# A change to a kernel

A Trainium2 kernel in Tile. Each change is traced through the code before it is run; then its result is given, and at the end why.

## The inputs

From the reference program:

~~~python
D_MODEL = 1024
BATCH = 1
SEQ = 1024
DEPTH = 2
MEM_TOKENS = 256
N_MIXERS = 2
MIX_WIDTH = 2 * D_MODEL
XATTN_WIDTH = MIX_WIDTH // 4
TOKEN_WIDTH = MIX_WIDTH - XATTN_WIDTH
XATTN_HEADS = 4
XATTN_HEAD_DIM = XATTN_WIDTH // XATTN_HEADS
S5_GROUP = 16
S5_STATE = 64
S5_GROUPS = TOKEN_WIDTH // S5_GROUP
GDN_HEAD_DIM = 128
GDN_V_HEADS = TOKEN_WIDTH // GDN_HEAD_DIM
GDN_QK_HEADS = GDN_V_HEADS // 2
GDN_QK_WIDTH = GDN_QK_HEADS * GDN_HEAD_DIM
CONV_WIDTH = 4
CHUNK = 64
NORM_EPS = 1e-6
S5_IN = 2 * TOKEN_WIDTH + 2 * XATTN_WIDTH
GDN_IN = 2 * GDN_QK_WIDTH + TOKEN_WIDTH + 2 * GDN_V_HEADS + TOKEN_WIDTH + 2 * XATTN_WIDTH
kernel_name = "hybrid_s5_gdn_xattn_trunk"
_first_inputs = setup_inputs
_narrow_inputs = setup_inputs
~~~

The reference program's inputs, by name, type and shape:

~~~text
x: float32 [1, 1024, 1024]
mem: float32 [1, 256, 1024]
norm_w: float32 [2, 1024]
w_out: float32 [2, 2048, 1024]
mem_norm_w: float32 [2, 1024]
w_mem_kv: float32 [2, 1024, 1024]
s5_w_in: float32 [1, 1024, 4096]
s5_lambda_re: float32 [1, 96, 64]
s5_lambda_im: float32 [1, 96, 64]
s5_log_step: float32 [1, 96]
s5_b_re: float32 [1, 96, 64, 16]
s5_b_im: float32 [1, 96, 64, 16]
s5_c_re: float32 [1, 96, 16, 64]
s5_c_im: float32 [1, 96, 16, 64]
s5_d: float32 [1, 1536]
s5_w_glu: float32 [1, 1536, 1536]
s5_b_glu: float32 [1, 1536]
gdn_w_in: float32 [1, 1024, 5656]
gdn_conv_w: float32 [1, 4, 3072]
gdn_a_log: float32 [1, 12]
gdn_dt_bias: float32 [1, 12]
gdn_norm_w: float32 [1, 128]
final_norm_w: float32 [1024]
~~~

## The kernel

This version passes the check below. Parts that the changes do not touch are left out, as marked.

~~~python
import math
from contextlib import ExitStack
from functools import partial
import concourse.bass as bass
import concourse.tile as tile
from concourse import mybir
from concourse._compat import with_exitstack
from concourse.masks import make_identity
F32 = mybir.dt.float32
F32R = mybir.dt.float32r
I32 = mybir.dt.int32
AF = mybir.ActivationFunctionType
ALU = mybir.AluOpType
MUL, ADD, SUB = ALU.mult, ALU.add, ALU.subtract
AX = mybir.AxisListType.X
PSUM = bass.MemoryType.PSUM
DRAM = bass.MemoryType.DRAM
MAGIC = 12582912.0
EPS = 1e-6
L = 1024
KD = 8
TAU = 8
NG = 96
class Kern:
    def __init__(self, tc, A, out):
        self.tc, self.nc, self.A, self.out = tc, tc.nc, A, out
        self.v, self.act, self.pe, self.pool = self.nc.vector, self.nc.scalar, self.nc.tensor, self.nc.gpsimd
        self.n = 0
    def tl(self, pool, shape, name, dt=F32, bufs=None):
        kw = {"bufs": bufs} if bufs else {}
        return pool.tile(list(shape), dt, name=name, tag=name, **kw)
    def once(self, pool, shape, name, dt=F32):
        self.n += 1
        return pool.tile(list(shape), dt, name=f"{name}_{self.n}", bufs=1)
    def dma(self, out, in_):
        self.nc.sync.dma_start(out=out, in_=in_)
    def tt(self, out, a, b, op, eng=None):
        (eng or self.v).tensor_tensor(out=out, in0=a, in1=b, op=op)
    def ts(self, out, a, s1, op0, s2=None, op1=None, eng=None):
        if op1 is None:
            (eng or self.v).tensor_scalar(out=out, in0=a, scalar1=s1, scalar2=None, op0=op0)
        else:
            (eng or self.v).tensor_scalar(out=out, in0=a, scalar1=s1, scalar2=s2, op0=op0, op1=op1)
    def stt(self, out, a, s, b, op0, op1):
        self.v.scalar_tensor_tensor(out=out, in0=a, scalar=s, in1=b, op0=op0, op1=op1)
    def split(self, src, hi, lo, eng=None):
        self.act.copy(hi, src)
        self.tt(lo, src, hi.bitcast(F32), SUB, eng)
# ... lines 49 to 56 left out
        for _ in range(3):
# ... lines 58 to 62 left out
    def mm3(self, ps, w, r, start, stop):
        (wh, wl), (rh, rl) = w, r
        mm = self.pe.matmul
        mm(ps, lhsT=wh, rhs=rh, start=start, stop=False)
        mm(ps, lhsT=wh, rhs=rl, start=False, stop=False)
        mm(ps, lhsT=wl, rhs=rh, start=False, stop=stop)
    def weight(self, src, cols=128, nk=8):
        raw = self.ring.tile([128, nk, cols], F32, name="wraw", tag="wraw")
        hi = self.ring.tile([128, nk, cols], F32R, name="whi", tag="whi")
        lo = self.ring.tile([128, nk, cols], F32R, name="wlo", tag="wlo")
        with self.tc.high_priority(offset=self.ahead):
            self.nc.scalar.dma_start(out=raw, in_=src)
            self.split(raw, hi, lo, self.wlo_eng)
        return hi, lo
    def project(self, pieces, rhs, n=512, m=128):
        at = (lambda c, k, s: rhs[k][c][:, s]) if isinstance(rhs, list) else (lambda c, k, s: rhs[c][:, k, s])
        toks = rhs[0][0].shape[1] if isinstance(rhs, list) else rhs[0].shape[2]
        nh = toks // n
        ps = [self.pp.tile([128, n], F32, name="pp", tag="pp") for _ in range(nh)]
        K = sum(p.shape[1] for p in pieces)
        k = 0
        for p in pieces:
            hi, lo = self.weight(p, cols=p.shape[2], nk=p.shape[1])
            for j in range(p.shape[1]):
                for h in range(nh):
                    s = slice(h * n, h * n + n)
                    self.mm3(ps[h][0:m], (hi[:, j], lo[:, j]), (at(0, k, s), at(1, k, s)),
                             k == 0, k == K - 1)
                k += 1
        return ps
    def constants(self, cp):
        v = self.v
        self.ident = self.once(cp, (128, 128), "ident")
        make_identity(self.nc, self.ident)
        self.ones = self.once(cp, (128, 128), "ones")
        v.memset(self.ones, 1.0)
        for nm, shape in (("nw", (128, 2, 8)), ("mnw", (128, 2, 8)), ("fnw", (128, 8)),
                          ("s5_d", (128, 12)), ("b_glu", (128, 12)), ("conv_w", (128, 24, 4)),
                          ("gnw", (128, 1))):
            t = self.once(cp, shape, nm)
            self.dma(t, self.A[nm])
            setattr(self, nm, t)
    def square_sum(self, wp, acc, x, first, bufs=2, eng=None):
        if first:
            self.act.activation(acc, x, AF.Square)
            return
        sq = self.tl(wp, x.shape, "sq", bufs=bufs)
        if eng is not None:
            self.tt(sq, x, x, MUL, eng)
        else:
            self.act.activation(sq, x, AF.Square)
        self.tt(acc, acc, sq, ADD)
    def rstd_cols(self, wp, acc, nch, name):
        nt = acc.shape[1] // 128
        ss = self.pa.tile([128, 512], F32, name="ps_a", tag="ps_a")
        for t in range(nt):
            self.pe.matmul(ss[:, t:t + 1], lhsT=acc[:, 128 * t:128 * t + 128], rhs=self.ones[:, 0:1],
                           start=True, stop=True)
        var = self.tl(wp, (128, nt), name + "v", bufs=1)
        self.ts(var, ss[:, 0:nt], 1.0 / nch, MUL, EPS, ADD)
        return self.rsqrt(wp, var, (128, nt), name)
    def on_partitions(self, wp, cols, name):
        out = []
        nt = cols.shape[1]
        for t0 in range(0, nt, 4):
            n = min(4, nt - t0)
            rb = self.pa.tile([128, 512], F32, name="ps_a", tag="ps_a")
            for t in range(n):
                dg = self.tl(wp, (128, 128), name + "dg", bufs=2)
                self.ts(dg, self.ident, cols[:, t0 + t:t0 + t + 1], MUL)
                self.pe.matmul(rb[:, 128 * t:128 * t + 128], lhsT=self.ones, rhs=dg, start=True, stop=True)
            out.append(rb[:, 0:128 * n])
        return out
    def rows_to(self, dst, halves):
        o = 0
        for r in halves:
            self.act.copy(dst[:, o:o + r.shape[1]], r)
            o += r.shape[1]
    def weighted(self, x, w, hi, lo):
        self.act.activation(hi, x, AF.Copy, scale=w)
        self.stt(lo, x, w, hi.bitcast(F32), MUL, SUB)
    def memory(self, wp):
        mt = self.once(wp, (128, 8, 256), "memT")
        acc = self.once(wp, (128, 256), "macc")
        for k in range(8):
            self.dma(mt[:, k], self.A["memT"][k])
            self.square_sum(wp, acc, mt[:, k], k == 0)
        mcol = self.rstd_cols(wp, acc, 1024, "mn")
        mrow = self.once(wp, (128, 256), "mrow")
        self.rows_to(mrow, self.on_partitions(wp, mcol, "mn"))
        for layer in range(2):
# ... lines 154 to 156 left out
            for ct in range(8):
                ps, = self.project([self.A["w_kv"][layer, ct]], (hh, hl), n=256)
                t = self.tl(wp, (128, 256), "kvt", bufs=2)
                self.tt(t, ps, mrow, MUL)
                if ct >= 4:
                    pt = self.pa.tile([128, 512], F32, name="ps_a", tag="ps_a")
# ... lines 163 to 166 left out
                self.dma(self.kvd[layer][ct], t)
    def scaled(self, out, ps, rb, fn=None):
        n = ps[0].shape[1]
        for i, p in enumerate(ps):
            s = slice(n * i, n * i + n)
            with self.tc.high_priority(offset=self.ahead):
                self.tt(out[:, s], p, rb[:, s], MUL)
        if fn is not None:
            self.act.activation(out, out, fn)
    def attention_inputs(self, h, wq, wg, rhs, wp):
        for w, dst, fn in ((wq, self.qx[h], None), (wg, self.gx[h], AF.Silu)):
            t = self.tl(wp, (128, L), "pj")
            self.scaled(t, self.project([w], rhs), rhs[2], fn)
            self.dma(dst, t)
    def attention(self, layer, h, half, ap, dst):
        scale = 128 ** -0.5
        hs = slice(512 * half, 512 * half + 512)
        kv = []
        for o in (0, 4):
            raw = self.tl(ap, (128, 256), f"kvr{o}")
            self.dma(raw, self.kvd[layer][o + h])
            kv.append([self.tl(ap, (128, 256), f"kv{o}{i}", F32R) for i in "hl"])
            self.split(raw, *kv[-1])
        (kh, kl), (vh, vl) = kv
        q, sg = self.tl(ap, (128, 512), "q"), self.tl(ap, (128, 512), "sg")
        self.dma(q, self.qx[h][:, hs])
        self.dma(sg, self.gx[h][:, hs])
        qh, ql = self.tl(ap, (128, 512), "qh", F32R), self.tl(ap, (128, 512), "ql", F32R)
        self.split(q, qh, ql)
        pr = self.tl(ap, (128, 4, 256), "pr")
        mx, sm = self.tl(ap, (128, 4), "mx"), self.tl(ap, (128, 4), "sm")
        for t2 in range(2):
            sc = self.pa.tile([128, 2, 256], F32, name="ps_a", tag="ps_a")
            for j in range(2):
                t = 2 * t2 + j
                s = slice(128 * t, 128 * t + 128)
                self.mm3(sc[:, j], (qh[:, s], ql[:, s]), (kh, kl), True, True)
            m = mx[:, 2 * t2:2 * t2 + 2]
            self.v.tensor_reduce(out=m, in_=sc, axis=AX, op=ALU.max)
            self.ts(m, m, -scale, MUL)
            for j in range(2):
                t = 2 * t2 + j
                self.act.activation(pr[:, t], sc[:, j], AF.Exp, bias=mx[:, t:t + 1], scale=scale,
                                    accum_out=sm[:, t:t + 1])
        self.v.reciprocal(out=sm, in_=sm)
        for t in range(4):
            self.ts(pr[:, t], pr[:, t], sm[:, t:t + 1], MUL)
        ph, pl = self.tl(ap, (128, 2, 512), "ph", F32R), self.tl(ap, (128, 2, 512), "pl", F32R)
        for b in range(2):
            pt = self.pa.tile([128, 512], F32, name="ps_a", tag="ps_a")
            for t in range(4):
                self.pe.transpose(pt[:, 128 * t:128 * t + 128], pr[:, t, 128 * b:128 * b + 128], self.ident)
            self.act.copy(ph[:, b], pt)
            self.tt(pl[:, b], pt, ph[:, b].bitcast(F32), SUB)
        po = self.pa.tile([128, 512], F32, name="ps_a", tag="ps_a")
        for b in range(2):
            d = slice(128 * b, 128 * b + 128)
            self.mm3(po, (vh[:, d], vl[:, d]), (ph[:, b], pl[:, b]), b == 0, b == 1)
        yx = self.tl(ap, (128, 512), "yx")
        self.tt(yx, po, sg, MUL)
        self.dma(dst[:, hs], yx)
    def s5_parameters(self, pool, tmp):
        nc, v, tt, ts, stt, A = self.nc, self.v, self.tt, self.ts, self.stt, self.A
        f = math.factorial
        def T(shape=(128, NG), dt=F32):
            return self.once(tmp, shape, "s5t", dt)
        def P(name, shape=(128, NG)):
            t = self.once(pool, shape, "s5" + name)
            setattr(self, "s5" + name, t)
            return t
# ... lines 237 to 308 left out
        BR, BI, CR, CI = P("BR", (128, NG, 8)), P("BI", (128, NG, 8)), P("CR", (128, NG, 9)), P("CI", (128, NG, 9))
# ... lines 310 to 353 left out
    def s5_groups(self, ct, wp):
        nc, v, act, pe, tt, ts = self.nc, self.v, self.act, self.pe, self.tt, self.ts
        pl = self.pool
        ud, yd = self.ud[ct], self.yd[ct]
        def T(name, shape, bufs=None):
            return self.tl(wp, shape, name, F32, bufs)
        def PA():
            return self.pa.tile([128, 4, 128], F32, name="ps_a", tag="ps_a")
        U = T("U", (128, 8, 128))
# ... lines 363 to 366 left out
        M = self.s5M[ct % 2]
# ... lines 368 to 371 left out
        for hf in range(2):
# ... lines 373 to 375 left out
        for t, src in ((y, yd), (u, ud)):
            self.dma(t.rearrange("c (t k) -> c t k", t=TAU), src.rearrange("t c k -> c t k"))
        self.stt(y, u, self.s5_d[:, ct:ct + 1], y, MUL, ADD)
        act.activation(y, y, AF.Gelu_apprx_tanh)
        self.dma(self.gy[ct], y)
    def s5_maps(self, ct, hf, wp, bcs8, ks):
        nc, v, act, pe, tt, ts = self.nc, self.v, self.act, self.pe, self.tt, self.ts
        pl = self.pool
        def T(name, shape, bufs=None):
            return self.tl(wp, shape, name, F32, bufs)
        def PA():
            return self.pa.tile([128, 4, 128], F32, name="ps_a", tag="ps_a")
        if True:
# ... lines 389 to 392 left out
            def bc(t):
                return t[:, ga:gb].unsqueeze(2).broadcast_to([128, 4, 16])
# ... lines 395 to 400 left out
            def pw(t, k):
                return t[:, ga:gb].unsqueeze(3).broadcast_to([128, 4, k, 16])
            def mt(t, k):
                return t.unsqueeze(2).broadcast_to([128, 4, k, 16])
# ... lines 405 to 424 left out
            def gf(t):
                return t[:, ga:gb].unsqueeze(2).broadcast_to([128, 4, 128])
# ... lines 427 to 434 left out
            SC = 6.283184
# ... lines 436 to 438 left out
    def s5_scan(self, ct, hf, wp, U, M, ys, ei, er, wb, wc):
        v, act, pe, tt = self.v, self.act, self.pe, self.tt
        ga = 8 * ct + 4 * hf
        def T(name, shape, bufs=None):
            return self.tl(wp, shape, name, F32, bufs)
        def PA():
            return self.pa.tile([128, 4, 128], F32, name="ps_a", tag="ps_a")
        if True:
# ... lines 447 to 463 left out
            S = T("vs", (128, 4, 128))
# ... lines 465 to 474 left out
    def hidden(self, hp):
        return (self.once(hp, (128, KD, L), "hh", F32R), self.once(hp, (128, KD, L), "hl", F32R),
                self.once(hp, (128, L), "hr"))
    def layer1(self):
        tc, A = self.tc, self.A
        P = partial(tc.tile_pool, reuse_waits="tile")
        with P(name="h1", bufs=1) as hp:
            h = self.hidden(hp)
            with P(name="s5p", bufs=1, side="right") as sp:
                with P(name="s5tmp", bufs=1, side="right") as tmp, P(name="mem", bufs=1, side="right") as mp:
                    with P(name="ld1", bufs=1, side="right") as wp:
                        acc = self.once(wp, (128, L), "acc")
                        for k in range(KD):
                            x = self.tl(wp, (128, L), "x", bufs=4)
                            self.dma(x, A["xT"][k])
                            self.weighted(x, self.nw[:, 0, k:k + 1], h[0][:, k], h[1][:, k])
                            self.square_sum(wp, acc, x, k == 0, eng=self.pool if k in (3, 5, 7) else None)
                        col = self.rstd_cols(wp, acc, 1024, "n1")
                        self.rows_to(h[2], self.on_partitions(wp, col, "n1"))
                        for i in range(2):
# ... lines 495 to 498 left out
                    self.s5_parameters(sp, tmp)
                with P(name="s5w", bufs=2, side="right") as wp:
                    for i in range(24):
                        if 2 <= i < 12:
                            self.s5_input(i, h, wp)
                        elif i >= 12:
                            t = self.tl(wp, (128, L), "pj")
                            self.scaled(t, self.project([A["s5_w_in"][i]], h), h[2], AF.Silu)
                            self.dma(self.gate[i - 12], t)
                        if i in self.s5_at:
                            self.s5_groups(self.s5_at.index(i), wp)
                    for hd in range(4):
                        self.attention_inputs(hd, A["s5_w_in"][24 + hd], A["s5_w_in"][28 + hd], h, wp)
        with P(name="y1", bufs=1) as yp, P(name="glu", bufs=2, side="right") as wp, \
                P(name="at1", bufs=1, side="right") as ap:
            yh, yl = self.once(yp, (128, 12, L), "yh", F32R), self.once(yp, (128, 12, L), "yl", F32R)
            for k in range(12):
                t = self.tl(wp, (128, L), "yr")
                self.nc.scalar.dma_start(out=t, in_=self.gy[k])
                self.split(t, yh[:, k], yl[:, k])
            for ct in range(12):
                w = A["w_glu"][ct]
                ps = self.project([w[:, 0:6], w[:, 6:12]], (yh, yl))
                y, g = self.tl(wp, (128, L), "ye"), self.tl(wp, (128, L), "ge")
                self.dma(y, self.gy[ct])
                self.dma(g, self.gate[ct])
                self.tt(y, y, g, MUL, self.pool)
                for j, p in enumerate(ps):
                    s = slice(512 * j, 512 * j + 512)
                    sg = self.tl(wp, (128, 512), "sig")
                    self.act.activation(sg, p, AF.Sigmoid, bias=self.b_glu[:, ct:ct + 1])
                    self.tt(y[:, s], y[:, s], sg, MUL)
                self.dma(self.yT[ct], y)
                if ct < 8:
                    self.attention(0, ct // 2, ct % 2, ap, self.yT[12 + ct // 2])
        st2 = ExitStack()
        hp = st2.enter_context(P(name="h2", bufs=1))
        h = self.hidden(hp)
        with P(name="yo", bufs=1, side="right") as yp, P(name="x1", bufs=1, side="right") as xp:
            acc = self.once(xp, (128, L), "acc")
            nat = lambda t: t.rearrange("p (k t) -> p t k", t=TAU)
            per = lambda t: t.rearrange("p (t k) -> p t k", t=4)
            for half in range(2):
                hs, ts_ = slice(512 * half, 512 * half + 512), slice(4 * half, 4 * half + 4)
                y = self.half_tiles(yp, 512, lambda i: 2 if i < 7 else 1)
                for i, k in enumerate([12, 13, 14, 15] + list(range(12))):
                    t = self.tl(xp, (128, 512), "yr", bufs=3)
                    self.nc.scalar.dma_start(out=t, in_=self.yT[k, :, hs])
                    self.split(t, y[i][0], y[i][1])
                for ct in range(KD):
                    w = A["w_out"][0, ct]
                    x = self.tl(xp, (128, 512), "xr", bufs=2)
                    self.dma(x, A["xT"][ct][:, hs])
                    p, = self.project([w[:, 0:8], w[:, 8:16]], y)
                    self.tt(x, p, x, ADD)
                    self.dma(self.x1[ct][:, hs], x)
                    hi, lo = (nat(t[:, ct])[:, ts_] for t in h[0:2])
                    w = self.nw[:, 1, ct:ct + 1]
                    self.act.activation(hi, per(x), AF.Copy, scale=w)
                    self.stt(lo, per(x), w, hi.bitcast(F32), MUL, SUB)
                    av = nat(acc)[:, ts_]
                    if ct == 0:
                        self.act.activation(av, per(x), AF.Square)
                    else:
                        sq = self.tl(xp, (128, 512), "sq", bufs=2)
                        self.act.activation(sq, x, AF.Square)
                        self.tt(av, av, per(sq), ADD)
            col = self.rstd_cols(xp, acc, 1024, "n2")
            self.rows_to(h[2], self.on_partitions(xp, col, "n2"))
        return st2, h
    def half_tiles(self, yp, n, bufs):
        return [[self.tl(yp, (128, n), f"o{c}{i}", F32R, bufs(i)) for c in "hl"] for i in range(16)]
    def s5_input(self, i, h, wp):
        t = self.tl(wp, (128, L), "pj")
        self.scaled(t, self.project([self.A["s5_w_in"][i]], h), h[2])
        self.dma(self.ud[i].rearrange("t c k -> c t k"), t.rearrange("c (t k) -> c t k", t=TAU))
    def gdn_scalars(self, sp, wp, h):
        v, act, pe, tt, ts, stt, A = self.v, self.act, self.pe, self.tt, self.ts, self.stt, self.A
        def P(name):
            t = self.once(sp, (128, 8, 12), "g" + name)
            setattr(self, "g" + name, t)
            return t
        def T():
            return self.once(wp, (128, 8, 12), "gt")
        ps = self.project([A["g_w_ab"]], h, m=24)
        ab = self.once(wp, (24, L), "ab")
        self.scaled(ab, [p[0:24] for p in ps], h[2][0:24])
        pt = self.pa.tile([128, 512], F32, name="ps_a", tag="ps_a")
# ... lines 587 to 592 left out
        def bc(t):
            return t.unsqueeze(1).broadcast_to([128, 8, 12])
# ... lines 595 to 609 left out
        tri, sel = self.once(wp, (128, 128), "tri"), self.once(wp, (128, 128), "sel")
        self.pool.affine_select(out=tri, in_=self.ones, pattern=[[1, 128]], compare_op=ALU.is_ge, fill=0.0,
                                base=0, channel_multiplier=-1)
        self.pool.affine_select(out=sel, in_=self.ones, pattern=[[0, 128]], compare_op=ALU.is_ge, fill=0.0,
                                base=-127, channel_multiplier=1)
        pg = self.pa.tile([128, 512], F32, name="ps_a", tag="ps_a")
        flat = lambda t: t.rearrange("p c h -> p (c h)")
        pe.matmul(pg[:, 0:96], lhsT=tri, rhs=flat(g), start=True, stop=True)
        G, eG, dl, eL = P("G"), P("eG"), P("dl"), P("eL")
        act.copy(flat(G), pg[:, 0:96])
        pl = self.pa.tile([128, 512], F32, name="ps_a", tag="ps_a")
# ... lines 621 to 626 left out
    def rows(self, wp, t, dst):
        pr = self.pa.tile([128, 512], F32, name="ps_a", tag="ps_a")
        self.pe.transpose(pr[0:96, 0:128], t.rearrange("p c h -> p (c h)"), self.ident)
        sb = self.once(wp, (96, 128), "rows")
        self.act.copy(sb, pr[0:96, 0:128])
        self.dma(dst, sb)
    def conv(self, ct, h, wp):
        ps = self.project([self.A["g_w_in"][ct]], h)
        x, o = self.tl(wp, (128, L + 3), "cx"), self.tl(wp, (128, L), "co")
        self.v.memset(x[:, 0:3], 0.0)
        self.scaled(x[:, 3:3 + L], ps, h[2])
        self.ts(o, x[:, 0:L], self.conv_w[:, ct, 0:1], MUL)
        for j in range(1, 4):
            self.stt(o, x[:, j:j + L], self.conv_w[:, ct, j:j + 1], o, MUL, ADD)
        self.act.activation(o, o, AF.Silu)
        self.dma(self.qkv[ct], o)
        return o
    def token_major(self, wp, ct, o):
        for c4 in range(2):
            pt = self.pa.tile([128, 4, 128], F32, name="ps_a", tag="ps_a")
# ... lines 647 to 657 left out
    def gdn_norms(self, sp, wp):
        tt, ts, act = self.tt, self.ts, self.act
# ... lines 660 to 665 left out
        rk2 = self.rk.unsqueeze(3).broadcast_to([128, 8, 6, 2])
        v4 = lambda t: t.rearrange("p c (h e) -> p c h e", e=2)
        br = self.once(wp, (128, 8, 12), "br")
        tt(v4(br), v4(self.gbe), rk2, MUL)
# ... lines 670 to 673 left out
    def g_tiles(self, gp):
        once, v = self.once, self.v
        self.negm = once(gp, (128, 128), "negm")
        v.memset(self.negm, 0.0)
        self.pool.affine_select(out=self.negm, in_=self.negm, pattern=[[1, 128]], compare_op=ALU.is_ge,
                                fill=-1e30, base=0, channel_multiplier=-1)
        self.Nb = [once(gp, (128, 6, 128), "N") for _ in range(2)]
        self.T64 = [once(gp, (64, 6, 64), "T64") for _ in range(2)]
        for t in self.Nb + self.T64:
            self.pool.memset(t, 0.0)
    def load_kq(self, c, hf, gp):
        cs = slice(128 * c, 128 * c + 128)
        kq = self.tl(gp, (128, 3, 2, 128), "kq")
        for i, t0 in ((0, 6), (1, 0)):
            self.dma(kq[:, :, i], self.qkvd[t0 + 3 * hf:t0 + 3 * hf + 3, :, cs].rearrange("t p k -> p t k"))
        return kq
    def g_scores(self, c, hf, gp):
        act, pe, tt, stt = self.act, self.pe, self.tt, self.stt
# ... lines 692 to 701 left out
        AT, MT = self.tl(gp, sh, "AT"), self.tl(gp, sh, "MT")
        for j in range(3):
            ps = self.pa.tile([128, 2, 128], F32, name="ps_a", tag="ps_a")
            pe.matmul(ps, lhsT=kq[:, j, 0], rhs=kq[:, j], start=True, stop=True)
            rk = self.rk[:, c, 3 * hf + j:3 * hf + j + 1]
            e2 = slice(2 * j, 2 * j + 2)
            for i, (o, e) in enumerate(((MT, Eb), (AT, E))):
                stt(o[:, e2], ps[:, i].unsqueeze(1).broadcast_to([128, 2, 128]), rk, e[:, e2], MUL, MUL)
        for b in range(4):
            s = slice(32 * b, 32 * b + 32)
            self.dma(self.Dm[c // 2][c % 2, b, 6 * hf:6 * hf + 6].rearrange("h j i -> j h i"), MT[s, :, s])
        self.dma(self.ATd[c, hf], AT)
        Lm = self.tl(gp, (128, 6, 96), "L", bufs=8)
        for h0, n in ((0, 4), (4, 2)):
            pt = self.pa.tile([128, 4, 128], F32, name="ps_a", tag="ps_a")
            for h in range(n):
                pe.transpose(pt[:, h], MT[:, h0 + h], self.ident)
            h1 = slice(h0, h0 + n)
            act.copy(Lm[32:64, h1, 0:32], pt[32:64, 0:n, 0:32])
            act.copy(Lm[64:128, h1], pt[64:128, 0:n, 0:96])
        return Lm
    def g_blocks(self, pair, gp):
        n = 96
        M, N = self.tl(gp, (n, 32, 32), "XM", bufs=1), self.tl(gp, (n, 32, 32), "XN", bufs=1)
        flat = "c b h j i -> (c b h) (j i)"
        self.dma(M.rearrange("p j i -> p (j i)"), self.Dm[pair].rearrange(flat))
        self.pool.memset(N, 0.0)
        self.v.memset(N.rearrange("p a b -> p (a b)")[:, 0:1024:33], 1.0)
        for m in range(31, 0, -1):
            w = 32 - m
            t = self.tl(gp, (n, 256), "XT", bufs=1)[:, 0:m * w].rearrange("p (j i) -> p j i", i=w)
            self.tt(t, M[:, 0:m, m:m + 1].broadcast_to([n, m, w]),
                    N[:, m:m + 1, m:32].broadcast_to([n, m, w]), MUL)
            self.tt(N[:, 0:m, m:32], N[:, 0:m, m:32], t, SUB)
        T = self.tl(gp, (n, 32, 32), "XM", bufs=1)
        self.act.copy(T, N.rearrange("p j i -> p i j"))
        for dst, src in ((self.Dn, N), (self.Dt, T)):
            self.dma(dst[pair].rearrange(flat), src.rearrange("p j i -> p (j i)"))
    def g_inverse(self, c, hf, gp, Lm):
        act, pe = self.act, self.pe
        N, T64 = self.Nb[hf], self.T64[hf]
        T22 = self.tl(gp, (128, 6, 32), "T22")
        h6 = slice(6 * hf, 6 * hf + 6)
        for b in range(4):
            s = slice(32 * b, 32 * b + 32)
            self.dma(N[s, :, s], self.Dn[c // 2][c % 2, b, h6].rearrange("h j i -> j h i"))
        for b in range(2):
            s = slice(32 * b, 32 * b + 32)
            self.dma(T64[s, :, s], self.Dt[c // 2][c % 2, b, h6].rearrange("h i j -> i h j"))
        self.dma(T22[64:96], self.Dt[c // 2][c % 2, 2, h6].rearrange("h i j -> i h j"))
        y = self.pa.tile([128, 6, 32], F32, name="ps_a", tag="ps_a")
        for h in range(6):
            for a, b in ((0, 32), (64, 96)):
                pe.matmul(y[a:a + 32, h], lhsT=Lm[b:b + 32, h, a:a + 32], rhs=N[b:b + 32, h, b:b + 32],
                          start=True, stop=True, tile_position=(b, a))
        Y1 = self.tl(gp, (128, 6, 32), "Y1")
        for a in (0, 64):
            act.copy(Y1[a:a + 32], y[a:a + 32])
        z = self.pa.tile([128, 6, 32], F32, name="ps_a", tag="ps_a")
        for h in range(6):
            pe.matmul(z[0:32, h], lhsT=T64[0:32, h, 0:32], rhs=Y1[0:32, h], start=True, stop=True,
                      tile_position=(0, 0))
            pe.matmul(z[32:64, h], lhsT=Y1[0:32, h], rhs=T64[0:32, h, 0:32], start=True, stop=True,
                      tile_position=(0, 32))
            pe.matmul(z[64:96, h], lhsT=T22[64:96, h], rhs=Y1[64:96, h], start=True, stop=True,
                      tile_position=(64, 64))
        act.mul(N[0:32, :, 32:64], z[0:32], -1.0)
        act.mul(N[64:96, :, 96:128], z[64:96], -1.0)
        act.mul(T64[32:64, :, 0:32], z[32:64], -1.0)
        y2 = self.pa.tile([128, 6, 64], F32, name="ps_a", tag="ps_a")
        for h in range(6):
            pe.matmul(y2[0:64, h], lhsT=Lm[64:128, h, 0:64], rhs=N[64:128, h, 64:128], start=True, stop=True,
                      tile_position=(64, 0))
        Y2 = self.tl(gp, (64, 6, 64), "Y2")
        act.copy(Y2, y2[0:64])
        z2 = self.pa.tile([128, 6, 64], F32, name="ps_a", tag="ps_a")
        for h in range(6):
            pe.matmul(z2[0:64, h], lhsT=T64[:, h], rhs=Y2[:, h], start=True, stop=True, tile_position=(0, 0))
        act.mul(N[0:64, :, 64:128], z2[0:64], -1.0)
        self.dma(self.Nd[c, hf], N)
    def gate_tile(self, g, h, wp):
        t = self.tl(wp, (128, L), "gg")
        self.scaled(t, self.project([self.A["g_w_in"][24 + g]], h), h[2], AF.Silu)
        self.dma(self.gate2[g], t)
    def g_step(self, c, hf, gp):
        act, pe, tt, ts, stt = self.act, self.pe, self.tt, self.ts, self.stt
        cs = slice(128 * c, 128 * c + 128)
        sh = (128, 6, 128)
        h6 = slice(6 * hf, 6 * hf + 6)
        S = self.S
        def two(n=(4, 2)):
            return [self.pa.tile([128, 4, 128], F32, name="ps_a", tag="ps_a") for _ in n]
        def parts(ps):
            return ((slice(0, 4), ps[0]), (slice(4, 6), ps[1][:, 0:2]))
        def col(t):
            return t[:, c, h6].unsqueeze(2).broadcast_to([128, 6, 128])
        kq = self.load_kq(c, hf, gp)
        AT, N, vT = (self.tl(gp, sh, nm) for nm in ("AT", "N", "vT"))
        kt = self.tl(gp, (128, 3, 128), "kt")
        self.dma(N, self.Nd[c, hf])
        self.dma(AT, self.ATd[c, hf])
        self.dma(vT, self.qkvd[12 + 6 * hf:18 + 6 * hf, :, cs].rearrange("t p k -> p t k"))
        self.dma(kt, self.kt[c, :, 3 * hf:3 * hf + 3, :])
        r = self.tl(gp, sh, "r")
        ps = two()
        for h in range(6):
            pe.transpose(ps[h // 4][:, h % 4], vT[:, h], self.ident)
        for s, p in parts(ps):
            tt(r[:, s], p, col(self.gbe)[:, s], MUL)
        ps = two()
        for j in range(3):
            h = 6 * hf + 2 * j
            pe.matmul(ps[j // 2][:, 2 * (j % 2):2 * (j % 2) + 2], lhsT=kq[:, j, 0], rhs=S[:, h:h + 2],
                      start=True, stop=True)
        for h in range(6):
            stt(r[:, h], ps[h // 4][:, h % 4], self.nbr[:, c, 6 * hf + h:6 * hf + h + 1], r[:, h], MUL, ADD)
        ps = two()
        for h in range(6):
            pe.matmul(ps[h // 4][:, h % 4], lhsT=N[:, h], rhs=r[:, h], start=True, stop=True)
        vn, vd = self.tl(gp, sh, "vn"), self.tl(gp, sh, "vd")
        for s, p in parts(ps):
            tt(vd[:, s], p, col(self.dlr)[:, s], MUL)
            act.copy(vn[:, s], p)
        ps = two()
        for j in range(3):
            h = 6 * hf + 2 * j
            pe.matmul(ps[j // 2][:, 2 * (j % 2):2 * (j % 2) + 2], lhsT=kq[:, j, 1], rhs=S[:, h:h + 2],
                      start=True, stop=True)
        o = self.tl(gp, sh, "o")
        for h in range(6):
            act.activation(o[:, h], ps[h // 4][:, h % 4], AF.Copy,
                           scale=self.geG[:, c, 6 * hf + h:6 * hf + h + 1])
        ps = two()
        for j in range(3):
            pe.matmul(ps[j // 2][:, 2 * (j % 2):2 * (j % 2) + 2], lhsT=kt[:, j], rhs=vd[:, 2 * j:2 * j + 2],
                      start=True, stop=True)
        for h in range(6):
            q = 6 * hf + h
            stt(S[:, q], S[:, q], self.geL[:, c, q:q + 1], ps[h // 4][:, h % 4], MUL, ADD)
        ps = two()
        for h in range(6):
            pe.matmul(ps[h // 4][:, h % 4], lhsT=AT[:, h], rhs=vn[:, h], start=True, stop=True)
        for s, p in parts(ps):
            tt(o[:, s], o[:, s], p, ADD)
        ss = self.tl(gp, (128, 6), "oss")
        for h in range(6):
            sq = self.tl(gp, (128, 128), "osq")
            act.activation(sq, o[:, h], AF.Square, accum_out=ss[:, h:h + 1])
        rq = self.rq[:, c, 3 * hf:3 * hf + 3].unsqueeze(2).broadcast_to([128, 3, 2])
        s2 = ss.rearrange("p (j e) -> p j e", e=2)
        tt(s2, s2, rq, MUL)
        tt(s2, s2, rq, MUL)
        ts(ss, ss, 1.0 / 128, MUL, EPS, ADD)
        y = self.rsqrt(gp, ss, (128, 6), "on")
        y2 = y.rearrange("p (j e) -> p j e", e=2)
        tt(y2, y2, rq, MUL)
        tt(o, o, y.unsqueeze(2).broadcast_to([128, 6, 128]), MUL)
        oT = self.tl(gp, sh, "oT")
        ps = two()
        for h in range(6):
            pe.transpose(ps[h // 4][:, h % 4], o[:, h], self.ident)
        for s, p in parts(ps):
            act.activation(oT[:, s], p, AF.Copy, scale=self.gnw)
        self.dma(self.oT[6 * hf:6 * hf + 6, :, cs].rearrange("t p k -> p t k"), oT)
    def out2(self, q, yp, wp):
        n = 256
        hs = slice(n * q, n * q + n)
        y = self.half_tiles(yp, n, lambda i: 2)
        for i, k in enumerate([12, 13, 14, 15] + list(range(12))):
            t = self.tl(wp, (128, n), "zr", bufs=2)
            if k >= 12:
                self.dma(t, self.yT2[k - 12, :, hs])
            else:
                g = self.tl(wp, (128, n), "zg", bufs=2)
                self.dma(t, self.oT[k, :, hs])
                self.dma(g, self.gate2[k][:, hs])
                self.tt(t, t, g, MUL, self.pool)
            self.split(t, y[i][0], y[i][1])
        xo = self.tl(yp, (128, 8, n), "xo", bufs=2)
        acc = self.tl(wp, (128, n), "facc", bufs=2)
        yield
        for ct in range(KD):
            w = self.A["w_out"][1, ct]
            x = self.tl(wp, (128, n), "xr", bufs=2)
            k = slice(n // TAU * q, n // TAU * (q + 1))
            self.dma(x.rearrange("p (t k) -> p t k", t=TAU),
                     self.x1[ct].rearrange("p (t k) -> p t k", t=TAU)[:, :, k])
            p, = self.project([w[:, 0:8], w[:, 8:16]], y, n=n)
            self.tt(xo[:, ct].rearrange("p (k t) -> p k t", t=TAU), x.rearrange("p (t k) -> p k t", t=TAU),
                    p.rearrange("p (k t) -> p k t", t=TAU), ADD)
            self.square_sum(wp, acc, xo[:, ct], ct == 0)
            yield
        col = self.rstd_cols(wp, acc, 1024, "fn")
        rb, = self.on_partitions(wp, col, "fn")
        for k in range(KD):
            self.stt(xo[:, k], xo[:, k], self.fnw[:, k:k + 1], rb, MUL, MUL)
            self.dma(self.out[k][:, hs], xo[:, k])
    def layer2(self, st, h):
        tc, A = self.tc, self.A
        P = partial(tc.tile_pool, reuse_waits="tile")
        gs = ExitStack()
        sp = gs.enter_context(P(name="gs", bufs=1, side="right"))
        self.ssq = self.once(sp, (128, 8, 12), "ssq")
        with P(name="gtmp", bufs=1, side="right") as wp:
            self.gdn_scalars(sp, wp, h)
        with P(name="cv", bufs=2, side="right") as wp:
            for ct in range(12):
                o = self.conv(ct, h, wp)
                self.token_major(wp, ct, o)
            with P(name="gn", bufs=1, side="right") as np_:
                self.gdn_norms(sp, np_)
            with P(name="g1", bufs=2, side="right") as gp:
                self.g_tiles(gp)
                units = [[(c, hf) for c in (2 * p, 2 * p + 1) for hf in range(2)] for p in range(4)]
                Lm = {}
                for p in range(5):
                    if p < 4:
                        Lm[p] = [self.g_scores(c, hf, gp) for c, hf in units[p]]
                    if p > 0:
                        self.g_blocks(p - 1, gp)
                    for ct in range(12 + 3 * p, 15 + 3 * p) if p < 4 else ():
                        self.conv(ct, h, wp)
                    if p > 0:
                        self.attention_inputs(p - 1, A["g_w_in"][35 + p], A["g_w_in"][39 + p], h, wp)
                        for (c, hf), l in zip(units[p - 1], Lm.pop(p - 1)):
                            self.g_inverse(c, hf, gp, l)
        gp = gs.enter_context(P(name="g2", bufs=2, side="right"))
        self.S = self.once(gp, (128, 12, 128), "S")
        self.v.memset(self.S, 0.0)
        with P(name="at2", bufs=1, side="right") as ap:
            for c in range(4):
                for hf in range(2):
                    self.g_step(c, hf, gp)
                for g in range(3 * c, 3 * c + 3):
                    self.gate_tile(g, h, ap)
                for half in range(2):
                    self.attention(1, c, half, ap, self.yT2[c])
        st.close()
        with P(name="o2", bufs=2) as yp, P(name="o2w", bufs=1) as wp:
            fill = self.chain(self.out2(q, yp, wp) for q in range(4))
            for c in range(4, 8):
                for hf in range(2):
                    self.g_step(c, hf, gp)
                for _ in range(5 if c < 7 else 3):
                    next(fill)
            for _ in fill:
                pass
        gs.close()
    @staticmethod
    def chain(gens):
        for g in gens:
            yield from g
    def build(self):
        tc = self.tc
        with ExitStack() as st:
            E = st.enter_context
            dr = E(tc.tile_pool(name="dram", bufs=1, space=DRAM))
            def D(name, n, shape=(128, L)):
                return [dr.tile(list(shape), F32, name=f"{name}{i}") for i in range(n)]
            self.ud, self.yd = D("ud", 12, (TAU, 128, 128)), D("yd", 12, (TAU, 128, 128))
            self.gy, self.gate = D("gy", 12), D("gate", 12)
            self.yT = dr.tile([16, 128, L], F32, name="yT")
            self.x1, self.gate2 = D("x1", 8), D("gate2", 12)
            self.yT2 = dr.tile([4, 128, L], F32, name="yT2")
            self.qkvd = dr.tile([24, 128, L], F32, name="qkv")
            self.qkv = [self.qkvd[i] for i in range(24)]
            self.kt = dr.tile([8, 128, 6, 128], F32, name="ktok")
            self.oT = dr.tile([12, 128, L], F32, name="oTd")
            self.kvd = [D(f"kv{i}", 8, (128, 256)) for i in range(2)]
            self.qx, self.gx = D("qx", 4), D("gx", 4)
            self.Grow, self.Brow = (dr.tile([96, 128], F32, name=n) for n in ("Grow", "Brow"))
            self.Dm, self.Dn, self.Dt = (D(n, 4, (2, 4, 12, 32, 32)) for n in ("Dm", "Dn", "Dt"))
            self.ATd, self.Nd = (dr.tile([8, 2, 128, 6, 128], F32, name=n) for n in ("ATd", "Nd"))
            cp = E(tc.tile_pool(name="const", bufs=1))
            self.ring = E(tc.tile_pool(name="ring", bufs=2))
            self.pp = E(tc.tile_pool(name="pp", bufs=4, space=PSUM))
            self.pa = E(tc.tile_pool(name="pa", bufs=4, space=PSUM))
            self.s5_at = [1, 2, 4, 5, 6, 8, 9, 10, 12, 13, 14, 16]
            self.wlo_eng, self.ahead = self.v, 600
            self.constants(cp)
            self.layer2(*self.layer1())
@with_exitstack
def tile_trunk(ctx, tc, A, out):
    Kern(tc, A, out).build()
def _layout(I):
    import numpy as np
    I = {k: np.asarray(v) for k, v in I.items()}
    def wt(w):
        k, n = w.shape
        return w.reshape(k // 128, 128, n // 128, 128).transpose(2, 1, 0, 3)
    def cols(a):
        return a.reshape(-1, 128).T
    w5, wg = I["s5_w_in"][0], I["gdn_w_in"][0]
    pm = np.arange(1536).reshape(12, 8, 16).transpose(0, 2, 1).reshape(-1)
    w5 = np.concatenate([w5[:, :1536][:, pm], w5[:, 1536:3072][:, pm], w5[:, 3072:]], 1)
    w_glu, b_glu, s5_d = I["s5_w_glu"][0][pm][:, pm], I["s5_b_glu"][0][pm], I["s5_d"][0][pm]
    w_out = [np.concatenate([I["w_out"][0][:1536][pm], I["w_out"][0][1536:]]), I["w_out"][1]]
    bt = [I[n][0].transpose(1, 0, 2) for n in ("s5_b_re", "s5_b_im")]
    ct = [I[n][0].transpose(2, 0, 1) for n in ("s5_c_re", "s5_c_im")]
    two = lambda p: np.concatenate(p, 0)
    out = {
        "xT": I["x"][0].reshape(128, 8, 1024).transpose(2, 1, 0).reshape(8, 128, 1024),
        "memT": I["mem"][0].T.reshape(8, 128, 256),
        "nw": np.stack([cols(a) for a in I["norm_w"]], 1),
        "mnw": np.stack([cols(a) for a in I["mem_norm_w"]], 1),
        "fnw": cols(I["final_norm_w"]),
        "w_kv": np.stack([wt(w) for w in I["w_mem_kv"]]),
        "w_out": np.stack([wt(w) for w in w_out]),
        "s5_w_in": wt(w5),
        "lam_re": two([I["s5_lambda_re"][0].T] * 2),
        "lam_im": two([I["s5_lambda_im"][0].T] * 2),
        "log_step": I["s5_log_step"],
        "s5_bc": np.stack([two(bt), two(bt[::-1]), two(ct), two(ct[::-1])], 1),
        "s5_d": cols(s5_d),
        "w_glu": wt(w_glu),
        "b_glu": cols(b_glu),
        "g_w_in": wt(np.concatenate([wg[:, :3072], wg[:, 3096:]], 1)),
        "g_w_ab": wg[:, 3072:3096].reshape(8, 128, 24).transpose(1, 0, 2),
# ... lines 1020 to 1026 left out
def _program(arrays):
    import numpy as np
    import concourse.bacc as bacc
    nc = bacc.Bacc("TRN2", target_bir_lowering=False, num_devices=1)
    A = {k: nc.dram_tensor(f"in_{k}_dram", a.shape, mybir.dt.from_np(a.dtype), kind="ExternalInput").ap()
         for k, a in arrays.items()}
    out = nc.dram_tensor("out_0_dram", (8, 128, 1024), F32, kind="ExternalOutput").ap()
    with tile.TileContext(nc) as tc:
        tile_trunk(tc, A, out)
    return nc
def kernel(**inputs):
    import numpy as np
    from concourse.bass_utils import run_bass_kernel_spmd as run
    arrays = _layout(inputs)
    nc = _program(arrays)
    r = run(nc, [{f"in_{k}_dram": a for k, a in arrays.items()}], core_ids=[0])
    got = r.results[0]["out_0_dram"]
    return np.ascontiguousarray(got.reshape(1024, 1024).T).reshape(1, 1024, 1024)
~~~

## The check

Each version is built for the chip and then run in the instruction-level simulator with its race detector on. The run must end, and the outputs must be finite and agree with the reference within bounds. A version can fail by a data race, a semaphore race, a deadlock, NaN or inf, wrong values, a read of memory that it has not written, or a refusal by the build. The simulator fills memory that was never written with NaN and refuses most reads of bytes that still belong to an earlier tile. Tile gives a tile its slot at its first write; tiles of one tag take their slots in the order in which the code first writes them, while other ready work may be reordered; a deadlock over slots is found when the kernel is built. The race detector takes semaphore waits and drains, with what follows from them, as order. Queue order serves between TensorE's matmuls and transposes, except in the row-tile case below; on another engine it does not order a compute instruction's write after an earlier compute instruction's read, whatever the distance. It also counts as data races, when nothing orders them, two engines on one PSUM bank and 32-partition quadrant, reads included; two matmuls from different row tiles of one tiling mode into one bank and quadrant; and two Pool instructions in which different Q7 cores both read or both write the same 16 partitions, the cores being counted from each operand's start partition. A wait on an engine's compute instruction covers its earlier compute instructions. Most reads of SBUF or PSUM bytes last written under another tensor's name are refused, padding included.

## Change 1, to the kernel above

~~~diff
--- before.py
+++ after.py
@@ -780,7 +780,7 @@
         act.mul(N[0:64, :, 64:128], z2[0:64], -1.0)
         self.dma(self.Nd[c, hf], N)
     def gate_tile(self, g, h, wp):
-        t = self.tl(wp, (128, L), "gg")
+        t = self.tl(wp, (128, L), "pj")
         self.scaled(t, self.project([self.A["g_w_in"][24 + g]], h), h[2], AF.Silu)
         self.dma(self.gate2[g], t)
     def g_step(self, c, hf, gp):
@@ -863,39 +863,44 @@
         for s, p in parts(ps):
             act.activation(oT[:, s], p, AF.Copy, scale=self.gnw)
         self.dma(self.oT[6 * hf:6 * hf + 6, :, cs].rearrange("t p k -> p t k"), oT)
-    def out2(self, q, yp, wp):
-        n = 256
-        hs = slice(n * q, n * q + n)
-        y = self.half_tiles(yp, n, lambda i: 2)
+    def out2_inputs(self, half, yp, wp):
+        hs = slice(512 * half, 512 * half + 512)
+        y = self.half_tiles(yp, 512, lambda i: 1)
         for i, k in enumerate([12, 13, 14, 15] + list(range(12))):
-            t = self.tl(wp, (128, n), "zr", bufs=2)
+            t = self.tl(wp, (128, 512), "zr", bufs=2)
             if k >= 12:
                 self.dma(t, self.yT2[k - 12, :, hs])
             else:
-                g = self.tl(wp, (128, n), "zg", bufs=2)
+                g = self.tl(wp, (128, 512), "zg", bufs=2)
                 self.dma(t, self.oT[k, :, hs])
                 self.dma(g, self.gate2[k][:, hs])
                 self.tt(t, t, g, MUL, self.pool)
             self.split(t, y[i][0], y[i][1])
-        xo = self.tl(yp, (128, 8, n), "xo", bufs=2)
-        acc = self.tl(wp, (128, n), "facc", bufs=2)
-        yield
+        return y
+    def out2(self, half, y, wp):
+        n = 512
+        hs = slice(n * half, n * half + n)
+        acc = self.tl(wp, (128, n), "facc")
+        xo = []
         for ct in range(KD):
             w = self.A["w_out"][1, ct]
             x = self.tl(wp, (128, n), "xr", bufs=2)
-            k = slice(n // TAU * q, n // TAU * (q + 1))
+            k = slice(n // TAU * half, n // TAU * (half + 1))
             self.dma(x.rearrange("p (t k) -> p t k", t=TAU),
                      self.x1[ct].rearrange("p (t k) -> p t k", t=TAU)[:, :, k])
-            p, = self.project([w[:, 0:8], w[:, 8:16]], y, n=n)
-            self.tt(xo[:, ct].rearrange("p (k t) -> p k t", t=TAU), x.rearrange("p (t k) -> p k t", t=TAU),
+            p, = self.project([w[:, 0:8], w[:, 8:16]], y)
+            xo.append(self.tl(wp, (128, n), f"xo{ct}"))
+            self.tt(xo[ct].rearrange("p (k t) -> p k t", t=TAU), x.rearrange("p (t k) -> p k t", t=TAU),
                     p.rearrange("p (k t) -> p k t", t=TAU), ADD)
-            self.square_sum(wp, acc, xo[:, ct], ct == 0)
-            yield
+            self.square_sum(wp, acc, xo[ct], ct == 0)
+            if ct < KD - 1:
+                yield
         col = self.rstd_cols(wp, acc, 1024, "fn")
         rb, = self.on_partitions(wp, col, "fn")
         for k in range(KD):
-            self.stt(xo[:, k], xo[:, k], self.fnw[:, k:k + 1], rb, MUL, MUL)
-            self.dma(self.out[k][:, hs], xo[:, k])
+            self.stt(xo[k], xo[k], self.fnw[:, k:k + 1], rb, MUL, MUL)
+            self.dma(self.out[k][:, hs], xo[k])
+        yield
     def layer2(self, st, h):
         tc, A = self.tc, self.A
         P = partial(tc.tile_pool, reuse_waits="tile")
@@ -923,29 +928,45 @@
                         self.conv(ct, h, wp)
                     if p > 0:
                         self.attention_inputs(p - 1, A["g_w_in"][35 + p], A["g_w_in"][39 + p], h, wp)
-                        for (c, hf), l in zip(units[p - 1], Lm.pop(p - 1)):
+                        for i, ((c, hf), l) in enumerate(zip(units[p - 1], Lm.pop(p - 1))):
+                            if p == 4:
+                                self.gate_tile(i, h, wp)
                             self.g_inverse(c, hf, gp, l)
-        gp = gs.enter_context(P(name="g2", bufs=2, side="right"))
+        g2 = ExitStack()
+        gp = g2.enter_context(P(name="g2", bufs=2, side="right"))
         self.S = self.once(gp, (128, 12, 128), "S")
         self.v.memset(self.S, 0.0)
+        steps = iter([(c, hf) for c in range(8) for hf in range(2)])
+        attn = iter([(hd, half) for half in range(2) for hd in range(4)])
         with P(name="at2", bufs=1, side="right") as ap:
-            for c in range(4):
-                for hf in range(2):
-                    self.g_step(c, hf, gp)
-                for g in range(3 * c, 3 * c + 3):
-                    self.gate_tile(g, h, ap)
-                for half in range(2):
-                    self.attention(1, c, half, ap, self.yT2[c])
-        st.close()
-        with P(name="o2", bufs=2) as yp, P(name="o2w", bufs=1) as wp:
-            fill = self.chain(self.out2(q, yp, wp) for q in range(4))
-            for c in range(4, 8):
-                for hf in range(2):
-                    self.g_step(c, hf, gp)
-                for _ in range(5 if c < 7 else 3):
-                    next(fill)
-            for _ in fill:
+            def attend():
+                hd, half = next(attn)
+                self.attention(1, hd, half, ap, self.yT2[hd])
+            for g in range(4, 12):
+                if g < 10:
+                    self.g_step(*next(steps), gp)
+                self.gate_tile(g, h, ap)
+                if g < 8:
+                    attend()
+            st.close()
+            o2 = ExitStack()
+            yp = o2.enter_context(P(name="o2y", bufs=1))
+            for i in range(4):
+                self.g_step(*next(steps), gp)
+                if i == 2:
+                    y = self.out2_inputs(0, yp, yp)
+                attend()
+        wp = o2.enter_context(P(name="o2w", bufs=1))
+        fill = self.out2(0, y, wp)
+        for s in steps:
+            self.g_step(*s, gp)
+            next(fill)
+        g2.close()
+        with P(name="o2z", bufs=1, side="right") as y2p:
+            y = self.out2_inputs(1, y2p, yp)
+            for _ in self.chain((fill, self.out2(1, y, wp))):
                 pass
+        o2.close()
         gs.close()
     @staticmethod
     def chain(gens):
~~~

### Trace

1. The diff, in order.
 - `gate_tile`: tag `gg` becomes `pj`, shape still (128, 1024) F32.
 - `out2` is split. `out2_inputs(half, yp, wp)` fills 32 F32R tiles of 512 columns with bufs 1, through `zr` and `zg`. `out2(half, y, wp)` uses n = 512, eight tiles `xo0..xo7`, `facc` with one slot, `xr` with two, and moved yields.
 - `layer2`, p loop: gates 0 to 3 run at p == 4, from pool `cv`.
 - `layer2`, tail: new `g2` stack, iterators `steps` and `attn`, `st.close()` inside `at2`, pools `o2y`, `o2w`, `o2z`.

2. Tag `pj`. At p == 4, `attention_inputs` has used `pj` of `cv` (bufs 2) at (128, L). Gates 0..3 add four more tiles of the same shape, each written by `scaled`, passed through Silu and read by its DMA before its end. In `at2` (bufs 1) only `gate_tile` uses `pj`, just as only it used `gg`. A tile never needs its successor in the tag, so no slot cycle arises.

3. Are all twelve gates produced, and by valid weights? `for i, (...)` gives i = 0..3 from the four units of pair 3; `range(4, 12)` gives 4..11. Weights are `g_w_in[24 + g]`, 24..35; the conv uses 0..23 and attention 36..43. Every gate is written once, and `h` is live each time, since `st.close()` follows g = 11.

4. Step order. `steps` holds 16 pairs. g = 4..9 take (0,0) to (2,1), six steps. The next loop takes (3,0), (3,1), (4,0), (4,1). The last loop takes (5,0) to (7,1), six. Sum 6 + 4 + 6 = 16, in the order that the recurrence in `S` needs.

5. Does `out2_inputs(0)` read `oT` before it is written? At i == 2 the step (4,0) has just been traced, so chunks 0..3 with both halves are in, which is columns 0..511 of all twelve heads. It reads `hs` = 0..511. The step (4,0) writes 512..639, outside the read. A miscount by two steps would have read NaN; the count does not show one.

6. `yT2`. `attn` lists half 0 with hd 0..3, then half 1 with hd 0..3. g = 4..7 call `attend` four times, finishing half 0 before `out2_inputs(0)`. The i loop calls it four more times, finishing half 1 before `out2_inputs(1)`. `attention(1, hd, half, ap, self.yT2[hd])` matches the old argument meaning. Eight items, eight calls.

7. The generator. In `out2(0)` ct = 0..6 each end in a yield, ct = 7 has none, and one yield comes after the norm: eight in all. `next(fill)` runs six times, stopping at the yield of ct = 5; no StopIteration. Then `chain` runs ct 6, ct 7 and the norm, and then `out2(1)` whole. `out2(0, y, wp)` binds its arguments at the call, so rebinding `y` later does not alter it.

8. Are tiles of a closed pool still used? `y` of half 0 lies in `o2y`, closed only by `o2.close()`. `wp` is `o2w`, also in that stack. `zr` and `zg` for the second half come from `yp`, still open. `y` of half 1 lies in `o2z`, which stays open over the chain. `S` and the step tiles lie in `g2`, closed after the last step.

9. Closing order by side. Left: const, ring, h2; h2 closes, `o2y` opens, `o2w` opens, and they close in reverse. Right: gs, g2, at2; at2 closes, g2 closes, `o2z` opens and closes, gs closes. Each side is last in, first out. Closing h2 while later right pools are open already occurred with g2.

10. Space while `o2y` and `at2` are both open.
 - Left: const about 1,728; ring 6 × 4,096 = 24,576; `o2y` 32 × 2,048 + 4 × 2,048 = 73,728. Sum 100,032.
 - `g2`: nine 3,072 tiles, kt 1,536, osq 512 and small ones, about 29,850, doubled 59,700, plus S 6,144: about 65,850.
 - `at2`: kvr 2,048, kv 4,096, four of 2,048, pr 4,096, ph and pl 8,192, yx 2,048, pj 4,096, small 64: 32,832.
 - `gs`: partly unseen (`gdn_scalars`, `gdn_norms`), some 3 to 5 KB.
 The total is about 203,000 of about 212,800 bytes (the Trainium skill's SBUF page gives about 208 KiB usable). It is 4,096 above the earlier peak here, with h2 at 69,632, and leaves over 9,000.

11. Later phases. `o2w`: xo 16,384, xr 4,096, facc 2,048, sq 4,096, dg 1,024 and small, about 27,800. With left 100,032 and right about 69,300 that gives some 197,000. With `o2z` (65,536) in place of g2 the figure is nearly the same. Both fit.

12. Reused bytes. `o2y` overlies h2, whose last readers are the matmuls of gate 11; `o2w` reaches into at2's range; `o2z` overlies g2. All come from `tile_pool` with `reuse_waits="tile"`, and Tile makes the semaphores for releases, so a write to these bytes waits for the old accessors. Nothing bypasses it, as no manual semaphore or critical section appears.

13. Shapes in `out2`. `rhs[0][0].shape[1]` = 512 and n = 512 give nh = 1, so `p, =` unpacks. K = 16 matches 16 pairs. A PSUM tile of 512 F32 is 2 KiB, one bank, within the PSUM page's limit. `rstd_cols` gives nt = 4; `on_partitions` makes one rb of 512 columns, so `rb, =` unpacks. The last `stt` has one PSUM tensor input, rb, which VectorE may take.

14. Index maps. `k` = 64·half to 64·half + 64 out of 128 in each of eight t rows of `x1`; token = 8k + t, so half 0 gives 0..511. x viewed as (t k) and p as (k t) both give 8 × 64, matching `out[k][:, hs]`.

15. Single slots. `facc` and `xo{ct}` are rewritten in `out2(1)`, after the traced norm and output DMAs of half 0, none of which depends on half 1. `rb` takes one pa slot, and g_steps have all been traced by then. No cycle.

16. Weighing: no fault stands. The riskiest new access is the early read of `oT` and `yT2` half 0 at i == 2, closed by the order of `steps` and `attn` and Tile's tracked DRAM dependencies; next comes the space with `o2y` beside `at2`. The forecast is that the version passes.

Verdict before the run: it passes the check (chance of passing: 88 in 100).

### Result

The version passed the check.

## Why change 1 passed

A near version produced NaN or inf:

~~~text
NonfiniteError: yT2_126 has 65536 nan elements, 100%
~~~

From that version to this one:

~~~diff
--- before.py
+++ after.py
@@ -938,5 +938,5 @@
         self.v.memset(self.S, 0.0)
         steps = iter([(c, hf) for c in range(8) for hf in range(2)])
-        attn = iter([(hd, half) for hd in range(4) for half in range(2)])
+        attn = iter([(hd, half) for half in range(2) for hd in range(4)])
         with P(name="at2", bufs=1, side="right") as ap:
             def attend():
~~~

The place most easily broken is the read of `self.yT2[k - 12, :, hs]` by `out2_inputs(0, yp, yp)`, which now runs at `i == 2`, before all attention is done. It takes columns 0 to 511 of all four heads.

The line that keeps this right is `attn = iter([(hd, half) for half in range(2) for hd in range(4)])`. The trips g = 4 to 7 write half 0 of heads 0 to 3. The first two trips of the i loop then write half 1 of heads 0 and 1.

In the near version the head was the outer loop. The same six calls gave heads 0, 1 and 2 both halves, and head 3 had nothing when the read was traced. That read covers 128 × 512 = 65536 elements, the count in `yT2_126 has 65536 nan elements, 100%`. Head 3 is likely the slice meant, as the message names no head.

Tile orders a read after writes traced before it; it cannot supply a write that comes later in the code. This follows from the code and the message.

The same count holds for `oT`: (3,1), which completes columns 0 to 511, is traced one step before (4,0), and the read follows (4,0).

On a chip. No chip run of this version is shown, and a pass in the simulator leaves that open.

The trace in hindsight. The forecast was right. Step 6 decided it by listing the order of `attn` against `out2_inputs(0)`; step 5 did the same for `oT`.

Step 12 has one false phrase: h2's "last readers are the matmuls of gate 11". The pool also holds `hr`, and `self.tt(out[:, s], p, rb[:, s], MUL)` in `scaled` reads it on VectorE after those matmuls. The release must cover that read too, so the conclusion stands.

Recounted, 100,032, 32,832, 73,728 and the step counts hold. Step 10 estimated `gs`, partly from left-out lines; the pass settles that the space fits. It also settles, for the simulator, step 12's reliance on Tile's release waits.

To carry over. When a consumer is moved ahead of the end of its producers' loop, list which (head, half) pairs and chunks have been traced by that point and compare them with the exact slice read. The nesting order of an iterator alone can decide it.
